# A change to a kernel

A Trainium2 kernel in raw Bass. Each change is traced through the code before it is run; then its result is given, and at the end why.

## The inputs

From the reference program:

~~~python
D_MODEL = 2048
BATCH = 1
SEQ = 256
DEPTH = 1
A_HEADS = 16
A_HEAD_DIM = 128
IDX_HEADS = 16
IDX_DIM = 64
INDEX_TOPK_MAX = 256
B_HEADS = 16
Q_LORA = 512
KV_LORA = 512
QK_NOPE = 128
QK_ROPE = 64
V_HEAD = 128
ROPE_THETA = 10000.0
D_FF = 5632
CONV_W = 3
PLE_DIM = 256
N_BRANCH = 2
Q_BLOCK = 128
DEEPNORM_ALPHA = (2.0 * DEPTH) ** 0.25
DEEPNORM_BETA = (8.0 * DEPTH) ** -0.25
LN_EPS = 1e-5
RMS_EPS = 1e-6
NEG = -1e30
SPLITS = (
    A_HEADS * A_HEAD_DIM,
    A_HEAD_DIM,
    A_HEAD_DIM,
    IDX_HEADS * IDX_DIM,
    IDX_DIM,
    IDX_HEADS,
    Q_LORA,
    KV_LORA,
    QK_ROPE,
    N_BRANCH * D_MODEL,
)
D_IN = sum(SPLITS)
kernel_name = "hybrid_dsa_mla_convffn_deepnorm_block"
_drawn_inputs = setup_inputs
def setup_inputs(seed: int = 0) -> dict:
    key = jax.random.key(seed)
    ks = jax.random.split(key, 24)
    f32 = jnp.float32
    nrm = lambda k, shape, fan_in, gain=1.0: jax.random.normal(k, shape, f32) * (gain * fan_in ** -0.5)
    L = DEPTH
    return {
        'x': jax.random.normal(ks[0], (BATCH, SEQ, D_MODEL), f32),
        'p': jax.random.normal(ks[1], (DEPTH, BATCH, SEQ, PLE_DIM), f32),
        'w_in': nrm(ks[2], (L, D_MODEL, D_IN), D_MODEL),
        'q_a_norm': 1.0 + 0.02 * jax.random.normal(ks[3], (L, Q_LORA), f32),
        'kv_a_norm': 1.0 + 0.02 * jax.random.normal(ks[4], (L, KV_LORA), f32),
        'w_uq': nrm(ks[5], (L, Q_LORA, B_HEADS, QK_NOPE + QK_ROPE), Q_LORA),
        'w_uk': nrm(ks[6], (L, KV_LORA, B_HEADS, QK_NOPE), KV_LORA),
        'w_uv': nrm(ks[7], (L, KV_LORA, B_HEADS, V_HEAD), KV_LORA),
        'w_branch_a': nrm(ks[8], (L, A_HEADS * A_HEAD_DIM, D_MODEL), A_HEADS * A_HEAD_DIM),
        'w_branch_b': nrm(ks[9], (L, B_HEADS * V_HEAD, D_MODEL), B_HEADS * V_HEAD),
        'w_o': nrm(ks[10], (L, D_MODEL, D_MODEL), D_MODEL, DEEPNORM_BETA),
        'ln1_g': 1.0 + 0.02 * jax.random.normal(ks[11], (L, D_MODEL), f32),
        'ln1_b': 0.02 * jax.random.normal(ks[12], (L, D_MODEL), f32),
        'w_up': nrm(ks[13], (L, D_MODEL, 2 * D_FF), D_MODEL),
        'conv_w': nrm(ks[14], (L, CONV_W, 2 * D_FF), CONV_W),
        'conv_b': 0.02 * jax.random.normal(ks[15], (L, 2 * D_FF), f32),
        'w_down': nrm(ks[16], (L, D_FF, D_MODEL), D_FF, DEEPNORM_BETA),
        'w_pg': nrm(ks[17], (L, D_MODEL, D_MODEL), D_MODEL),
        'b_pg': 0.02 * jax.random.normal(ks[18], (L, D_MODEL), f32),
        'w_pe': nrm(ks[19], (L, PLE_DIM, D_MODEL), PLE_DIM),
        'ln2_g': 1.0 + 0.02 * jax.random.normal(ks[20], (L, D_MODEL), f32),
        'ln2_b': 0.02 * jax.random.normal(ks[21], (L, D_MODEL), f32),
    }
def setup_inputs(seed=0):
    import zlib
    import numpy as np
    out = dict(_drawn_inputs(seed))
    spreads = {}
    factors = {'q_a_norm': 8.0,
     'kv_a_norm': 8.0,
     'ln1_g': 3.007,
     'ln1_b': 2.985,
     'conv_b': 7.559,
     'b_pg': 64.0,
     'ln2_g': 8.28,
     'ln2_b': 7.958}
    for name, (base, spread) in spreads.items():
        noise = np.random.default_rng([zlib.crc32(name.encode()), seed]).standard_normal(out[name].shape)
        drawn = base * np.exp(spread * noise) if base else spread * noise
        out[name] = __import__('jax').numpy.asarray(drawn.astype(out[name].dtype))
    for name, factor in factors.items():
        out[name] = (out[name] * factor).astype(out[name].dtype)
    return out
~~~

## The kernel

This version passes the check below. Parts that the changes do not touch are left out, as marked.

~~~python
from contextlib import ExitStack
import numpy as np
import concourse.bass as bass
from concourse import mybir
F32 = mybir.dt.float32
F32R = mybir.dt.float32r
ALU = mybir.AluOpType
ACT = mybir.ActivationFunctionType
AX_X = mybir.AxisListType.X
P = 128
S = 256
D = 2048
HEADS = 16
HD = 128
ROPE = 64
LORA = 512
TOPK = 64
FF = 5632
PLE = 256
ALPHA = 2.0 ** 0.25
LN_EPS = 1e-5
RMS_EPS = 1e-6
NEG = -1e30
SCALE_A = HD ** -0.5
SCALE_B = (HD + ROPE) ** -0.5
RING = 4
TURNS = (2, 3)
AHEAD = 3
BLK = 8
UNIT = BLK * P
DT = D // P
FT = FF // P
LT = LORA // P
N_FEAT = 20
T_KIDX, T_WIDX, T_KA, T_VA, T_QIDX, T_CQ, T_CKV = 0, 1, 2, 3, 4, 12, 16
SC = P + S
BLOCKS = ((0, 0, P), (1, P, S))
U_FEAT, U_QA, U_UQ, U_UK, U_UV = 2 * N_FEAT, 2 * DT, 12, 8, 8
U_GATE, U_BRANCH, U_O, U_PLE, U_PG, U_UP = 4 * DT, 4 * DT, 2 * DT, 4, 2 * DT, 4 * FT
U_DOWN_TILE = -(-FT // BLK)
DOWN_LAST = FT - (U_DOWN_TILE - 1) * BLK
U_BEFORE_DOWN = U_FEAT + U_QA + U_UQ + U_UK + U_UV + U_GATE + U_BRANCH + U_O + U_PLE + U_PG + U_UP
U_ALL = U_BEFORE_DOWN + U_DOWN_TILE * DT
C_CONV = 0
C_SLOPE = C_CONV + 8 * FT
C_LN1G = C_SLOPE + HEADS
C_LN1B = C_LN1G + DT
C_LN2G = C_LN1B + DT
C_LN2B = C_LN2G + DT
C_BPG = C_LN2B + DT
C_QN = C_BPG + DT
C_KVN = C_QN + LT
C_EPS = C_KVN + LT
N_PAR = C_EPS + 3
K_IDENT, K_MEAN = 0, P
K_STAY = 2 * P
K_COS, K_SIN, K_ROT, K_DUP, K_DUPROT = 0, S, 2 * S, 2 * S + P, 2 * S + 2 * P
K_EARLY = 2 * S + 3 * P
FIRST_LOADS = (("x", 0), ("w", 0), ("x", 1), ("x", 2), ("w", 1), ("x", 3), ("w", 2), ("w", AHEAD))
GRAN = 2
NG = DT // GRAN
LN_DVE, LN_POOL = range(0, 4), range(4, NG)
class Count:
    def __init__(self, start=0):
        self.base, self.k = start, 0
    @property
    def value(self):
        return self.base + self.k
    def add(self, n=1):
        self.k += n
def repeat(eng, times, body, *counts):
    starts = [c.value for c, _ in counts]
    with eng.Fori(0, times) as i:
        for (c, n), s in zip(counts, starts):
            c.base, c.k = i * n + s, 0
        body(i)
        assert all(c.k == n for c, n in counts), [(c.k, n) for c, n in counts]
    for (c, n), s in zip(counts, starts):
        c.base, c.k = s + times * n, 0
def hybrid_block(nc, stream, x_t, p_t, params, consts_stay, consts_early, masks, out):
    with ExitStack() as ctx:
        def sb(name, shape, dt=F32):
            return ctx.enter_context(nc.sbuf_tensor(name, shape, dt))
        def overlay(*items):
            with ExitStack() as phase:
                return [phase.enter_context(nc.sbuf_tensor(n, s, d)) for n, s, d in items]
        def gap(name, kib):
            return (name, [P, kib * 256], F32)
# ... lines 89 to 124 left out
        res, _, ple = overlay(("res", [P, DT, S], F32), gap("g5", 95), ("ple", [P, DT, S], F32))
# ... lines 126 to 130 left out
        bank = [ctx.enter_context(nc.psum_tensor(f"bank{i}", [P, 2 * S], F32)) for i in range(8)]
        def sem(name):
            return ctx.enter_context(nc.semaphore(name))
# ... lines 134 to 157 left out
        res_tile, sq_done, ln_mm, ln_msq, ln_mean, ln_var, ln_std, ln_rstd = (sem(n) for n in (
            "res_tile", "sq_done", "ln_mm", "ln_msq", "ln_mean", "ln_var", "ln_std", "ln_rstd"))
        ln_scaled, ln_pool, out_dve, out_act = (sem(n) for n in ("ln_scaled", "ln_pool", "out_dve", "out_act"))
        x1_hi, x1_lo, x1_kept = (sem(n) for n in ("x1_hi", "x1_lo", "x1_kept"))
        ple_read = sem("ple_read")
# ... lines 163 to 165 left out
        dve_step = sem("dve_step")
        out_done = sem("out_done")
        def chunk(g):
            return res[:, GRAN * g:GRAN * g + GRAN]
        def over_tiles(v):
            return v[:].rearrange("p (o s) -> p o s", o=1).to_broadcast([P, GRAN, S])
        def ple_bank(s, k):
            return bank[2 + (2 * s + k) % 6]
        block = ctx.enter_context(nc.Block())
        @block.sync
        def _(sp):
# ... lines 177 to 181 left out
            def load_four(i):
                for s in range(RING):
                    sp.wait_ge(lo_done, i * RING + (s - RING + 1))
                    sp.dma_start(raw[:, s], stream[i * RING + s]).then_inc(loaded[s], 16)
# ... lines 186 to 201 left out
            for n in range(NG):
                g = n // 2 + n % 2 * len(LN_DVE)
                if g in LN_DVE:
                    sp.wait_ge(out_dve, GRAN * (g + 1))
                else:
# ... lines 207 to 211 left out
        def _(pe):
            U, T = Count(), Count()
            pe.sem_inc(mm_done, 1)
            pe.sem_inc(idx_mm, 1)
            pe.sem_inc(sc_b, 1)
            pe.sem_inc(pv_mm, 1)
            def block_mm(s, c, b, x, first, last):
                w = slice(c * P, c * P + P)
                pe.matmul(bank[b][:], w_hi[:, s, w], x, start=first, stop=False)
                return pe.matmul(bank[b][:, S:2 * S], w_lo[:, s, w], x[:, 0:S], start=False, stop=last)
            def take_unit():
                pe.wait_ge(lo_done, U.value + 1)
            def take_bank(users=2, ahead=0):
                pe.wait_ge(bank_free, T.value + (3 - users + ahead))
            def unit_of_tile(s, b, x, k0, n=BLK, first=False, last=False, need=None, ahead=0):
                take_unit()
                if first:
                    take_bank(ahead=ahead)
                for c in range(n):
                    if need:
                        need(k0 + c)
                    ins = block_mm(s, c, b, x[:, k0 + c], first and c == 0, last and c == n - 1)
                ins.then_inc(mm_done, 1)
                U.add()
                if last:
                    T.add()
            def two_tiles(xs, before=None, needs=(None, None)):
                def body(i):
                    for s in range(4):
                        if before and s % 2 == 0:
                            before(i)
                        unit_of_tile(s, s // 2, xs[s // 2], BLK * (s % 2), first=s % 2 == 0,
                                     last=s % 2 == 1, need=needs[s // 2])
                return body
            def by_turns(xs, needs):
                def body(i):
                    for s in range(4):
                        unit_of_tile(s, s % 2, xs[s % 2], BLK * (s // 2), first=s < 2, last=s >= 2,
                                     need=needs[s % 2], ahead=s % 2)
                return body
            def each(sem_, n):
                def need(k):
                    if k % n == 0:
                        pe.wait_ge(sem_, k // n + 1)
                return need
            def outputs(n):
                def need(k):
                    if k % 2 == 0 and n == 1 and k >= BLK:
                        pe.wait_ge(o_lo_pool, (k - BLK) // 2 + 1)
                    elif k % 2 == 0:
                        pe.wait_ge(o_lo, k // 2 + 1 + 4 * (k // BLK) + 4 * n)
                return need
            STD = ((U, 4), (T, 2))
            x2 = (x_hl, x_hl)
            def tiles_split(sem_, start=0):
                def need(k):
                    if DT - 4 <= k < DT:
                        pe.wait_ge(sem_, k + 1 + start)
                    elif k % 4 == 0:
                        pe.wait_ge(sem_, k + 4 + start)
                return need
            def tiles_of_unit(x, k0, nk, per, after=None):
                def body(i):
                    for s in range(4):
# ... lines 276 to 286 left out
                return body
            two_tiles(x2, needs=(each(x_lo, 4), None))(0)
            repeat(pe, N_FEAT // 2 - 1, two_tiles(x2), *STD)
            pe.wait_ge(kc_in, 16)
# ... lines 291 to 299 left out
            J = Count()
            def indexer(i):
                pe.wait_ge(qi_staged, J.value + 1)
                pe.wait_ge(relu_done, 2 * J.value + 2)
                for q, c0, nk in BLOCKS:
                    for b in range(2):
                        h = slice(ROPE * b, ROPE * b + ROPE)
                        key = feat[h, T_KIDX if b == 0 else T_WIDX]
                        ins = pe.matmul(bank[4 + b][:, c0:c0 + nk], qi_st[h, q * P:q * P + P],
                                        key[:, 0:nk], start=True, stop=True)
                ins.then_inc(idx_mm, 1)
                J.add()
# ... lines 312 to 323 left out
            J = Count()
            def rotate(i, s):
                pe.wait_ge(rot_done, J.value + 1)
                pe.matmul(bank[4 + s % 2][:, 0:S], ke[:, K_ROT:K_ROT + P],
                          qp[:, i * 4 + s], start=True, stop=True).then_inc(rot_mm, 1)
                J.add()
# ... lines 330 to 386 left out
            def norm_sums(w):
                for n in range(2):
                    pe.wait_ge(bank_free, T.value + 1 + n)
                    pe.wait_ge(row_added[n], (DT - 1) * (w + 1) + 2)
                    pe.matmul(bank[n][:, 0:S], mean_of, rows[:, n], start=True, stop=False)
                for n, (done, last) in enumerate(((res_tile, res[:, DT - 1]), (sq_done, sq[:, 1]))):
                    pe.wait_ge(done, DT * (w + 1))
                    pe.matmul(bank[n][:, 0:S], mean_of, last, start=False, stop=True).then_inc(ln_mm, 1)
            def embedding_unit(s):
                take_unit()
                for t in range(4):
                    o = ple_bank(s, t // 2)[:, t % 2 * S:t % 2 * S + S]
                    for k in range(2):
                        w = slice((t * 2 + k) * P, (t * 2 + k + 1) * P)
                        pe.matmul(o, w_hi[:, s, w], p_hl[:, k, 0:S], start=k == 0, stop=False)
                        pe.matmul(o, w_hi[:, s, w], p_hl[:, k, S:2 * S], start=False, stop=False)
                        ins = pe.matmul(o, w_lo[:, s, w], p_hl[:, k, 0:S], start=False, stop=k == 1)
                ins.then_inc(mm_done, 1)
                U.add()
            repeat(pe, DT // 2, by_turns((m_hl, m_hl), needs=(tiles_split(m_lo), None)), *STD)
            pe.wait_ge(p_lo, 1)
            embedding_unit(0)
# ... lines 409 to 412 left out
            embedding_unit(3)
            repeat(pe, DT // 2, by_turns((x1_hl, x1_hl), needs=(each(x1_lo, GRAN), None)), *STD)
            repeat(pe, FT, two_tiles((x1_hl, x1_hl)), *STD)
            def down(i):
                for s in range(2 * U_DOWN_TILE):
                    t, c = divmod(s, U_DOWN_TILE)
                    lastu = c == U_DOWN_TILE - 1
                    unit_of_tile(s % RING, t, act_hl, c * BLK, DOWN_LAST if lastu else BLK,
                                 first=c == 0, last=lastu, need=tiles_split(act_lo, 1) if t == 0 else None)
            repeat(pe, DT // 2, down, (U, 2 * U_DOWN_TILE), (T, 2))
            norm_sums(1)
        @block.scalar
        def _(act):
            U, T = Count(), Count()
            act.sem_inc(relu_done, 2)
            act.sem_inc(gate_th, 2)
            def split_hi(s, n=UNIT):
                v, turn = (s + AHEAD) % RING, (s + AHEAD) // RING
                act.wait_ge(loaded[v], (U.value - s) * (16 // RING) + 16 * (turn + 1))
                act.wait_ge(mm_done, U.value + 1)
                act.activation(w_hi[:, v, 0:n], raw[:, v, 0:n], ACT.Copy).then_inc(hi_done, 1)
            def read_half(b, scale=1.0):
                act.wait_ge(mm_done, U.value + 1)
                act.wait_ge(bank_free, T.value + 1)
                act.activation(half[:, b % 2], bank[b][:, 0:S], ACT.Copy, scale=scale).then_inc(half_done, 1)
                T.add()
            def two_tiles(scale=1.0, before=None, after=None, ends=(1, 3)):
                def body(i):
                    for s in range(4):
                        split_hi(s)
                        U.add()
                        if s % 2 and before:
                            before(i)
                        if s in ends:
                            read_half(ends.index(s), scale)
                            if after:
                                after(i, ends.index(s))
                return body
            def tiles_of_unit(per, after=None):
                def body(i):
                    for s in range(4):
                        split_hi(s)
                        U.add()
                        for t in range(per):
                            read_half((2 + s * per + t) % 4)
                        if after:
                            after(s)
                return body
            STD = ((U, 4), (T, 2))
# ... lines 462 to 473 left out
            J = Count()
            def indexer(i):
                act.wait_ge(idx_mm, J.value + 2)
                for b in range(2):
                    act.wait_ge(idx_used, 2 * J.value + 1 + b)
                    act.activation(rel[:, b], bank[4 + b][:, 0:SC], ACT.Relu).then_inc(relu_done, 1)
                J.add()
            repeat(act, 4, two_tiles(before=indexer), *STD, (J, 2))
            act.wait_ge(par_in, 16)
            for n in range(2):
                act.wait_ge(rms_mm, n + 1)
                k = SCALE_B ** 2 if n == 0 else 1.0
                e = C_EPS + (2 if n == 0 else 1)
                act.activation(c_std[:, n], bank[6 + n][:, 0:S], ACT.Sqrt, scale=D / (LORA * k),
                               bias=par[:, e:e + 1]).then_inc(rms_std, 1)
            for n, t in enumerate((T_CQ, T_CKV)):
# ... lines 490 to 493 left out
            R = Count()
            def read_rotation(s):
                act.wait_ge(rot_mm, R.value + 1)
                act.wait_ge(rot_done, R.value + 1)
                act.activation(tmp[:, s % 2], bank[4 + s % 2][:, 0:S], ACT.Copy).then_inc(rot_read, 1)
                R.add()
            repeat(act, U_UQ // 4, tiles_of_unit(2), (U, 4), (T, 8))
            repeat(act, U_UK // 4, tiles_of_unit(2, after=read_rotation), (U, 4), (T, 8), (R, 4))
            def values(i):
                for s in range(4):
                    split_hi(s)
                    U.add()
                    act.wait_ge(mm_done, U.value + 1)
                    act.activation(v_mla[:, :, bass.ds(i * (4 * S) + s * S, S)],
                                   bank[s % 2][:].rearrange("p (b n) -> p b n", b=2), ACT.Copy
                                   ).then_inc(bank_free, 1)
                    T.add()
# ... lines 511 to 513 left out
            def heads(i):
                for par_ in range(2):
# ... lines 516 to 529 left out
                    act.wait_ge(bank_free, T.value + 2)
                    act.activation(gate[:, i * 4 + 2 * par_], tmp[:, 0], ACT.Tanh, scale=0.5).then_inc(gate_th, 1)
                    split_hi(3)
                    U.add()
# ... lines 534 to 537 left out
                    act.wait_ge(bank_free, T.value + 2)
                    act.activation(gate[:, i * 4 + 2 * par_ + 1], tmp[:, 1], ACT.Tanh, scale=0.5
                                   ).then_inc(gate_th, 1)
                    Hd.add()
# ... lines 542 to 554 left out
            N, A = Count(), Count()
            def squares(i, b):
                act.wait_ge(res_tile, N.value + 1)
                act.wait_ge(row_added[1], A.value + 1)
                A.add()
                act.activation(sq[:, b], res[:, i * 2 + b], ACT.Square).then_inc(sq_done, 1)
                N.add()
            def bring_sqrt_table():
                act.activation(eps_std[:], par[:, C_EPS:C_EPS + 1], ACT.Sqrt)
            def norm(w):
                act.wait_ge(ln_mean, w + 1)
                act.activation(var[:], mean[:], ACT.Square).then_inc(ln_msq, 1)
                act.wait_ge(ln_var, w + 1)
                act.activation(rstd[:], rstd[:], ACT.Sqrt, bias=par[:, C_EPS:C_EPS + 1]).then_inc(ln_std, 1)
# ... lines 569 to 572 left out
            def next_unit(s):
                split_hi(s)
                U.add()
            def keep_embedding(s):
                act.wait_ge(mm_done, first_ple + s + 2)
                for k in range(2):
                    act.activation(ple[:, 4 * s + 2 * k:4 * s + 2 * k + 2],
                                   ple_bank(s, k)[:].rearrange("p (t s) -> p t s", t=2), ACT.Copy
                                   ).then_inc(ple_read, 1)
            def x1_high(g):
                if g in LN_DVE:
                    act.wait_ge(ln_scaled, g + 1)
                    for t in range(GRAN * g, GRAN * g + GRAN):
                        act.activation(x1_hl[:, t, 0:S], res[:, t], ACT.Identity,
                                       bias=par[:, C_LN1B + t:C_LN1B + t + 1]).then_inc(x1_hi, 1)
                else:
                    act.wait_ge(ln_pool, g - LN_POOL[0] + 1)
                    t = slice(GRAN * g, GRAN * g + GRAN)
                    act.activation(x1_hl[:, t, 0:S], res[:, t], ACT.Copy).then_inc(x1_hi, GRAN)
# ... lines 592 to 607 left out
            G = Count()
            def pg_sigmoid(i, b):
                if b == 0:
                    return
                for b in range(2):
                    act.wait_ge(bank_free, T.value + 1 + b)
                    act.activation(tmp[:, b], tmp[:, b], ACT.Tanh, scale=0.5,
                                   bias=par[:, bass.ds(i * 2 + (C_BPG + b), 1)]).then_inc(pg_th, 1)
                for b in range(2):
                    act.wait_ge(pg_th, G.value + 1)
                    act.activation(tmp[:, b], tmp[:, b], ACT.Copy, scale=0.5, bias=0.5).then_inc(pg_sig, 1)
                    G.add()
            repeat(act, DT // 2, two_tiles(after=pg_sigmoid, ends=TURNS), *STD, (G, 2))
            J = Count()
            def silu_tanh(i, b):
                if b == 1:
                    act.wait_ge(cv_done, 2 * J.value + 1)
                    act.wait_ge(cv_free, J.value + 1)
                    act.activation(th[:], cv[:, 0], ACT.Tanh, scale=0.5).then_inc(th_done, 1)
                    act.wait_ge(th_done, J.value + 1)
                    act.activation(sig[:], th[:], ACT.Copy, bias=0.5, scale=0.5).then_inc(sig_done, 1)
                    J.add()
            repeat(act, FT, two_tiles(after=silu_tanh), *STD, (J, 1))
            def down(final):
                def body(i):
                    n_s = 2 * U_DOWN_TILE
                    for s in range(n_s):
                        if not (final and s + AHEAD >= n_s):
                            split_hi_down(s)
                        U.add()
                        if s % U_DOWN_TILE == U_DOWN_TILE - 1:
                            read_half(s // U_DOWN_TILE)
                            squares(i, s // U_DOWN_TILE)
                return body
            def split_hi_down(s):
                n = DOWN_LAST if (s + AHEAD) % U_DOWN_TILE == U_DOWN_TILE - 1 else BLK
                v, turn = (s + AHEAD) % RING, (s + AHEAD) // RING
                act.wait_ge(loaded[v], (U.value - s) * (16 // RING) + 16 * (turn + 1))
                act.wait_ge(mm_done, U.value + 1)
                act.activation(w_hi[:, v, 0:n * P], raw[:, v, 0:n * P], ACT.Copy).then_inc(hi_done, 1)
# ... lines 648 to 651 left out
            for g in LN_POOL:
                act.wait_ge(ln_pool, len(LN_POOL) + g - LN_POOL[0] + 1)
                for t in range(GRAN * g, GRAN * g + GRAN):
                    act.activation(res[:, t], res[:, t], ACT.Identity, scale=par[:, C_LN2G + t:C_LN2G + t + 1],
                                   bias=par[:, C_LN2B + t:C_LN2B + t + 1]).then_inc(out_act, 1)
        @block.vector
        def _(dve):
            U, T, H, V = Count(), Count(), Count(), Count()
            dve.sem_inc(bank_free, 2)
            dve.sem_inc(idx_used, 2)
            dve.sem_inc(rot_done, 2)
            dve.sem_inc(o_out, 2)
            def step(ins):
                ins.then_inc(dve_step, 1)
                V.add()
            def steps_done():
                dve.wait_ge(dve_step, V.value)
            def sub(o, a, b):
                return dve.tensor_tensor(o, a, b, ALU.subtract)
            def stt(o, a, s, b, op0, op1):
                return dve.scalar_tensor_tensor(out=o, in0=a, scalar=s, in1=b, op0=op0, op1=op1)
            def f32(ap):
                return ap.bitcast(F32)
            def split_lo(s, n=UNIT):
                v = (s + AHEAD) % RING
                dve.wait_ge(hi_done, U.value + (AHEAD + 1))
                sub(w_lo[:, v, 0:n], raw[:, v, 0:n], f32(w_hi[:, v, 0:n])).then_inc(lo_done, 1)
            def add_half(b, o, scale=1.0):
                dve.wait_ge(half_done, H.value + 1)
                stt(o, bank[b][:, S:2 * S], scale, half[:, b % 2], ALU.mult, ALU.add).then_inc(bank_free, 1)
                H.add()
                T.add()
            def tile_done():
                dve.wait_ge(bank_free, T.value + 2)
            def two_tiles(take, ends=(1, 3)):
                def body(i):
                    for s in range(4):
                        split_lo(s)
                        U.add()
                        if s in ends:
                            take(i, ends.index(s))
                return body
            STD = ((U, 4), (T, 2), (H, 2))
# ... lines 695 to 711 left out
            dve.wait_ge(bank_free, 2 + 4)
            step(dve.tensor_scalar(ka_s[:], feat[:, T_KA], SCALE_A, None, ALU.mult))
            steps_done()
            dve.sem_inc(pre_read, 1)
            step(dve.tensor_tensor(kpe[:], kpe[:], tmp[:, 0], ALU.add))
            steps_done()
            dve.sem_inc(pre_read, 1)
            J = Count()
            def q_and_indexer(i, b):
                add_half(b, qa[:, i * 2 + b])
                for e in range(2):
                    dve.wait_ge(relu_done, 2 * J.value + 3 + e)
                    dve.wait_ge(idx_used, 2 * J.value + 2 + e)
                    for q, c0, nk in BLOCKS:
                        ins = stt(score[:, c0:c0 + nk], rel[:, e, c0:c0 + nk],
                                  wix[:, q, bass.ds(i * 4 + (2 * b + e), 1)],
                                  score[:, c0:c0 + nk], ALU.mult, ALU.add)
                    ins.then_inc(idx_used, 1)
                J.add()
            repeat(dve, 4, two_tiles(q_and_indexer), *STD, (J, 2))
            dve.wait_ge(par_in, 16)
            def latent_norm(n):
                t = (T_CQ, T_CKV)[n]
                dve.wait_ge(rms_std, n + 1)
                step(dve.reciprocal(c_std[:, n], c_std[:, n]))
                steps_done()
                for k in range(LT):
                    g = (C_QN, C_KVN)[n] + k
                    stt(feat[:, t + k], feat[:, t + k], par[:, g:g + 1], c_std[:, n], ALU.mult, ALU.mult
                        ).then_inc(rms_n, 1)
            def latent_split(n):
                t, k = (T_CQ, T_CKV)[n], slice(LT * n, LT * n + LT)
                dve.wait_ge(rms_hi, n + 1)
                sub(c_hl[:, k, S:2 * S], feat[:, t:t + LT], f32(c_hl[:, k, 0:S])).then_inc(rms_lo, 1)
            latent_norm(0)
            step(dve.tensor_scalar(par[:, C_BPG:C_BPG + DT], par[:, C_BPG:C_BPG + DT], 0.5, None, ALU.mult))
            dve.wait_ge(caus_in, 16)
            dve.wait_ge(idx_used, 2 + HEADS)
            step(dve.tensor_tensor(score[:], score[:], caus[:], ALU.add))
            steps_done()
            step(dve.tensor_copy(work[:], score[:]))
            def topk_round():
                for q, c0, nk in BLOCKS:
                    steps_done()
                    dve.memset(spare[:], 0.0)
                    step(dve.max(top8[:, q], work[:, c0:c0 + nk]))
                    steps_done()
                    dve.memset(spare[:], 0.0)
                    step(dve.match_replace(out=work[:, c0:c0 + nk], in_to_replace=top8[:, q],
                                           in_values=work[:, c0:c0 + nk], imm_value=-3e38))
            def q_and_topk(first):
                def take(i, b):
                    add_half(b, qa[:, i * 2 + (DT // 2 + 2 * first + b)])
                    topk_round()
                return take
            two_tiles(q_and_topk(0))(0)
            latent_norm(1)
            two_tiles(q_and_topk(1))(0)
            latent_split(0)
            two_tiles(q_and_topk(2))(0)
            latent_split(1)
            two_tiles(q_and_topk(3))(0)
            gt, eq = rel[:, 0], rel[:, 1]
            def select(part):
                steps_done()
                if part == 0:
                    for q, c0, nk in BLOCKS:
                        c = slice(c0, c0 + nk)
                        step(dve.tensor_scalar(gt[:, c], score[:, c], top8[:, q, 7:8], None, ALU.is_gt))
                        step(dve.tensor_scalar(eq[:, c], score[:, c], top8[:, q, 7:8], None, ALU.is_equal))
                elif part == 1:
                    for q, c0, nk in BLOCKS:
                        c = slice(c0, c0 + nk)
                        step(dve.tensor_reduce(cnt[:, q:q + 1], gt[:, c], AX_X, ALU.add))
                        step(dve.tensor_tensor_scan(work[:, c], eq[:, c], eq[:, c], 0.0, ALU.add, ALU.max))
                elif part == 2:
                    step(dve.tensor_scalar(cnt[:], cnt[:], -1.0, float(TOPK), ALU.mult, ALU.add))
                    steps_done()
                    for q, c0, nk in BLOCKS:
                        c = slice(c0, c0 + nk)
                        step(stt(work[:, c], work[:, c], cnt[:, q:q + 1], eq[:, c], ALU.is_le, ALU.mult))
                else:
                    step(dve.tensor_tensor(work[:], work[:], gt, ALU.add))
                    steps_done()
                    step(dve.tensor_scalar(work[:], work[:], -1.0, -NEG, ALU.add, ALU.mult))
                    steps_done()
                    step(dve.tensor_tensor(madd[:], work[:], caus[:], ALU.add))
            R = Count()
            def rope_sum(j, b):
                dve.wait_ge(rot_mul, 2 * R.value + 2)
                dve.tensor_tensor(qp[:, j], qp[:, j], tmp[:, b], ALU.add).then_inc(rot_done, 1)
                R.add()
            def latent_tiles(base, rope, between=None):
                def body(i):
                    for s in range(4):
                        split_lo(s)
                        U.add()
                        if rope and s:
                            rope_sum(i * 4 + (s - 1), (s - 1) % 2)
                        for t in range(2):
                            add_half((2 * s + t + 2) % 4, qk[:, i * 8 + (base + 2 * s + t)])
                        if between:
                            between(s)
                    if rope:
                        rope_sum(i * 4 + 3, 1)
                return body
            latent_tiles(0, False, select)(0)
            steps_done()
            repeat(dve, U_UQ // 4 - 1, latent_tiles(8, False), (U, 4), (T, 8), (H, 8))
            repeat(dve, U_UK // 4, latent_tiles(24, True), (U, 4), (T, 8), (H, 8), (R, 4))
            def values(i):
                for s in range(4):
                    split_lo(s)
                    U.add()
                    T.add()
            repeat(dve, U_UV // 4, values, (U, 4), (T, 4))
            Hd = Count()
            dve.wait_ge(dist_in, 16)
            def gate_tile(b):
                dve.wait_ge(gate_th, G.value + 1)
                add_half(b, tmp[:, b])
                G.add()
            G = Count()
            def heads(i):
                for par_ in range(2):
                    h = Hd.value
                    split_lo(0)
                    U.add()
                    step(stt(bias[:], dist[:], par[:, bass.ds(i * 2 + (C_SLOPE + par_), 1)], madd[:],
                             ALU.mult, ALU.add))
                    steps_done()
                    dve.wait_ge(sc_a, h + 1)
                    step(dve.tensor_tensor(prob[:, 0], bank[2][:, 0:SC], bias[:], ALU.add))
                    dve.wait_ge(sc_b, h + 2)
                    step(dve.tensor_tensor(prob[:, 1], bank[3][:, 0:SC], caus[:], ALU.add))
                    steps_done()
                    for q, c0, nk in BLOCKS:
                        dve.tensor_reduce(nmx[:, :, q], prob[:, :, c0:c0 + nk], AX_X, ALU.max, negate=True
                                          ).then_inc(nmx_ready, 1)
                    split_lo(1)
                    U.add()
                    dve.wait_ge(exp_done, 4 * h + 4)
                    step(dve.reciprocal(rsm[:], sm[:]))
                    steps_done()
                    for m in range(2):
                        for q, c0, nk in BLOCKS:
                            c = 2 * m + q
                            dve.tensor_scalar(prob[:, m, c0:c0 + nk], prob[:, m, c0:c0 + nk],
                                              rsm[:, c:c + 1], None, ALU.mult).then_inc(prob_ready, 1)
                    gate_tile(0)
                    split_lo(2)
                    U.add()
                    dve.wait_ge(tr_mm, h + 1)
                    dve.wait_ge(pv_mm, h + 1)
                    dve.tensor_copy(prob_t[:, 1], bank[5][:, 0:SC]).then_inc(pt_b, 1)
                    split_lo(3)
                    U.add()
                    gate_tile(1)
                    dve.wait_ge(pv_mm, h + 2)
                    step(dve.tensor_scalar(qa[:, i * 2 + par_], bank[6 + par_][:, 0:S], 1.0, None, ALU.mult))
                    steps_done()
                    dve.tensor_scalar(qn[:, i * 2 + par_], bank[6 + par_][:, S:2 * S], 1.0, None, ALU.mult
                                      ).then_inc(o_out, 1)
                    Hd.add()
            repeat(dve, HEADS // 2, heads, (U, 8), (T, 4), (H, 4), (Hd, 2), (G, 4), (V, 10))
            n = 0
            dve.wait_ge(o_out, HEADS + 2)
            for src, dst, k0 in branch_inputs[0:3]:
                for k in range(k0, k0 + BLK, 2):
                    n += 1
                    dve.wait_ge(o_hi, n)
                    sub(dst[:, k:k + 2, S:2 * S], src[:, k:k + 2], f32(dst[:, k:k + 2, 0:S])).then_inc(o_lo, 1)
            dve.wait_ge(gate_th, 2 + 2 * DT)
            def split_tile(hl, j, v, done):
                step(dve.tensor_scalar(hl[:, j, 0:S], v, 1.0, None, ALU.mult))
                steps_done()
                sub(hl[:, j, S:2 * S], v, f32(hl[:, j, 0:S])).then_inc(done, 1)
            def gated(i, b):
                add_half(b, tmp[:, b], 0.5)
                tile_done()
                step(stt(tmp[:, b], gate[:, i * 2 + b], 1.0, tmp[:, b], ALU.add, ALU.mult))
                if b:
                    steps_done()
                    step(dve.tensor_tensor(merged[:], tmp[:, 0], tmp[:, 1], ALU.add))
                    steps_done()
                    split_tile(m_hl, i, merged[:], m_lo)
            repeat(dve, DT, two_tiles(gated, TURNS), *STD, (V, 4))
            dve.wait_ge(m_lo, DT)
            def norm(w):
                dve.wait_ge(ln_mm, 2 * w + 1)
                dve.tensor_copy(mean[:], bank[0][:, 0:S]).then_inc(ln_mean, 1)
                dve.wait_ge(ln_msq, w + 1)
                dve.wait_ge(ln_mm, 2 * w + 2)
                step(dve.tensor_tensor(var[:], bank[1][:, 0:S], var[:], ALU.subtract))
                steps_done()
                dve.tensor_scalar(rstd[:], var[:], 0.0, None, ALU.max).then_inc(ln_var, 1)
                dve.wait_ge(ln_mean, w + 1)
                centre(0)
                dve.wait_ge(ln_std, w + 1)
                step(dve.reciprocal(rstd[:], rstd[:]))
                steps_done()
                dve.sem_inc(ln_rstd, 1)
                for g in LN_DVE[1:]:
                    centre(g)
            def centre(g):
                step(sub(chunk(g), chunk(g), over_tiles(mean)))
            def scale(g, c_g):
                for t in range(GRAN * g, GRAN * g + GRAN):
                    step(stt(res[:, t], res[:, t], par[:, c_g + t:c_g + t + 1], rstd[:], ALU.mult, ALU.mult))
                steps_done()
            def x1_split(g):
                dve.wait_ge(x1_hi, GRAN * (g + 1))
                if g in LN_DVE:
                    for t in range(GRAN * g, GRAN * g + GRAN):
                        ins = stt(x1_hl[:, t, S:2 * S], res[:, t], par[:, C_LN1B + t:C_LN1B + t + 1],
                                  f32(x1_hl[:, t, 0:S]), ALU.add, ALU.subtract)
                else:
                    t = slice(GRAN * g, GRAN * g + GRAN)
                    ins = sub(x1_hl[:, t, S:2 * S], res[:, t], f32(x1_hl[:, t, 0:S]))
                ins.then_inc(x1_lo, 1)
            def next_unit(s):
                split_lo(s)
                U.add()
            def residual(i, b):
                add_half(b, tmp[:, b])
                tile_done()
                dve.wait_ge(res_in, 16)
                stt(res[:, i * 2 + b], res[:, i * 2 + b], ALPHA, tmp[:, b], ALU.mult, ALU.add).then_inc(res_tile, 1)
            repeat(dve, DT // 2, two_tiles(residual, TURNS), *STD)
            first_ple = U.value
            norm(0)
            for g in range(NG):
                if g in LN_DVE:
                    scale(g, C_LN1G)
                    dve.sem_inc(ln_scaled, 1)
                if g in (0, 1, 3, 4):
                    next_unit(U.value - first_ple)
                if g:
                    x1_split(g - 1)
            x1_split(NG - 1)
            dve.wait_ge(ple_read, 8)
            dve.wait_ge(x1_kept, 1)
            G = Count()
            def embed(i, b):
                add_half(b, tmp[:, b])
                if b == 0:
                    return
                for b in range(2):
                    t = i * 2 + b
                    dve.wait_ge(pg_sig, G.value + 1)
                    G.add()
                    step(dve.tensor_tensor(tmp[:, b], tmp[:, b], ple[:, t], ALU.mult))
                for b in range(2):
                    t = i * 2 + b
                    steps_done()
                    step(stt(res[:, t], res[:, t], ALPHA, tmp[:, b], ALU.mult, ALU.add))
            repeat(dve, DT // 2, two_tiles(embed, TURNS), *STD, (G, 2), (V, 4))
            steps_done()
            J = Count()
            step(dve.memset(u[:, :, 0:2], 0.0))
            steps_done()
            def conv(i, b):
                w = [par[:, bass.ds(i * 8 + (C_CONV + 4 * b + k), 1)] for k in range(4)]
                add_half(b, u[:, b, 2:S + 2])
                tile_done()
                dve.wait_ge(cv_free, J.value + 1)
                step(dve.tensor_scalar(cv[:, b], u[:, b, 2:S + 2], w[2], w[3], ALU.mult, ALU.add))
                steps_done()
                step(stt(cv[:, b], u[:, b, 1:S + 1], w[1], cv[:, b], ALU.mult, ALU.add))
                steps_done()
                stt(cv[:, b], u[:, b, 0:S], w[0], cv[:, b], ALU.mult, ALU.add).then_inc(cv_done, 1)
                if b == 1:
                    J.add()
            repeat(dve, FT, two_tiles(conv), *STD, (J, 1), (V, 4))
            def down(final):
                def body(i):
                    n_s = 2 * U_DOWN_TILE
                    for s in range(n_s):
                        if not (final and s + AHEAD >= n_s):
                            last = (s + AHEAD) % U_DOWN_TILE == U_DOWN_TILE - 1
                            split_lo(s, (DOWN_LAST if last else BLK) * P)
                        U.add()
                        if s % U_DOWN_TILE == U_DOWN_TILE - 1:
                            b = s // U_DOWN_TILE
                            t = i * 2 + b
                            add_half(b, tmp[:, b])
                            tile_done()
                            dve.tensor_tensor(res[:, t], res[:, t], tmp[:, b], ALU.add).then_inc(res_tile, 1)
                return body
            repeat(dve, DT // 2 - 1, down(False), (U, 2 * U_DOWN_TILE), (T, 2), (H, 2))
            down(True)(DT // 2 - 1)
            norm(1)
            for g in LN_DVE:
                scale(g, C_LN2G)
                for t in range(GRAN * g, GRAN * g + GRAN):
                    dve.tensor_scalar(res[:, t], res[:, t], par[:, C_LN2B + t:C_LN2B + t + 1], None, ALU.add
                                      ).then_inc(out_dve, 1)
        @block.gpsimd
        def _(pool):
            pool.sem_inc(row_added[0], 2)
            pool.sem_inc(row_added[1], 2)
            pool.wait_ge(bank_free, 2 + 12)
            with pool.Fori(0, HEADS // 2) as j:
                pool.wait_ge(idx_mm, j + 1)
                pool.tensor_copy(qi_st[:], feat[:, j + T_QIDX]).then_inc(qi_staged, 1)
            V, R = Count(), Count()
            pool.wait_ge(ke_in, 16)
            def step(ins):
                ins.then_inc(pool_step, 1)
                V.add()
            def steps_done():
                pool.wait_ge(pool_step, V.value)
            def rope(i):
                for s in range(4):
                    j = i * 4 + s
                    pool.wait_ge(rot_read, R.value + 1)
                    pool.tensor_tensor(tmp[:, s % 2], tmp[:, s % 2], ke[:, K_SIN:K_SIN + S], ALU.mult
                                       ).then_inc(rot_mul, 1)
                    pool.tensor_tensor(qp[:, j], qp[:, j], ke[:, K_COS:K_COS + S], ALU.mult
                                       ).then_inc(rot_mul, 1)
                    R.add()
            repeat(pool, U_UK // 4, rope, (R, 4))
            pool.wait_ge(rot_done, 2 + 8)
            pool.wait_ge(bank_free, 2 + N_FEAT + DT + 40)
            with pool.Fori(0, HEADS // 2) as i:
                for par_ in range(2):
                    pool.wait_ge(sc_b, i * 2 + (par_ + 1))
                    if par_ == 0:
                        pool.tensor_copy(qp_st[:], qp[:, i])
                    pool.tensor_copy(qa_st[:], qa[:, i * 2 + par_])
                    pool.tensor_copy(qn_st[:], qn[:, i * 2 + par_]).then_inc(q_staged, 1)
                    pool.wait_ge(pv_mm, i * 2 + (par_ + 1))
                    pool.wait_ge(bank_free, 2 + N_FEAT + DT + 40 + U_UV)
                    pool.tensor_copy(v_st[:], v_mla[:, :, bass.ds(i * (2 * HD) + par_ * HD, HD)]
                                     ).then_inc(v_staged, 1)
            for n, k in enumerate(range(BLK, DT, 2)):
                pool.wait_ge(o_hi, 3 * (BLK // 2) + n + 1)
                pool.tensor_tensor(ob_hl[:, k:k + 2, S:2 * S], qn[:, k:k + 2], ob_hl[:, k:k + 2, 0:S].bitcast(F32),
                                   ALU.subtract).then_inc(o_lo_pool, 1)
            pool.wait_ge(p_hi, 1)
            pool.tensor_tensor(p_hl[:, :, S:2 * S], p_raw[:], p_hl[:, :, 0:S].bitcast(F32), ALU.subtract
                               ).then_inc(p_lo, 1)
            A = Count()
            def add_row(w, t, b):
                for n, (done, new) in enumerate(((res_tile, res[:, t]), (sq_done, sq[:, b]))):
                    pool.wait_ge(row_added[n], A.value + 2)
                    pool.wait_ge(done, A.value + 1 + w)
                    pool.tensor_tensor(rows[:, n], rows[:, n], new, ALU.add).then_inc(row_added[n], 1)
                A.add()
            def add_rows(w):
                def body(i):
                    for b in range(2):
                        add_row(w, i * 2 + b, b)
                repeat(pool, DT // 2 - 1, body, (A, 2))
                add_row(w, DT - 2, 0)
            def clear_rows():
                step(pool.memset(rows[:], 0.0))
                steps_done()
            def norm(w):
                pool.wait_ge(sq_done, DT * (w + 1))
                pool.wait_ge(ln_mean, w + 1)
                for c in LN_POOL:
                    step(pool.tensor_tensor(chunk(c), chunk(c), over_tiles(mean), ALU.subtract))
                steps_done()
                pool.wait_ge(ln_rstd, w + 1)
                for g in LN_POOL:
                    ins = pool.tensor_tensor(chunk(g), chunk(g), over_tiles(rstd), ALU.mult)
                    if w == 0:
                        step(ins)
                        steps_done()
                        for t in range(GRAN * g, GRAN * g + GRAN):
                            ins = pool.tensor_scalar(res[:, t], res[:, t], par[:, C_LN1G + t:C_LN1G + t + 1],
                                                     par[:, C_LN1B + t:C_LN1B + t + 1], ALU.mult, ALU.add)
                    ins.then_inc(ln_pool, 1)
            pool.wait_ge(m_lo, DT)
            clear_rows()
            add_rows(0)
            norm(0)
            for g in LN_DVE:
                pool.wait_ge(x1_lo, g + 1)
                for t in range(GRAN * g, GRAN * g + GRAN):
                    step(pool.tensor_scalar(res[:, t], res[:, t], 1.0, par[:, C_LN1B + t:C_LN1B + t + 1],
                                            ALU.mult, ALU.add))
            steps_done()
            pool.sem_inc(x1_kept, 1)
            J = Count()
            pool.sem_inc(cv_free, 1)
            pool.sem_inc(act_lo, 1)
            def activate(j):
                pool.wait_ge(act_lo, J.value + 1)
                pool.wait_ge(sig_done, J.value + 1)
                step(pool.tensor_tensor(av[:], sig[:], cv[:, 0], ALU.mult))
                pool.wait_ge(cv_done, 2 * J.value + 2)
                steps_done()
                step(pool.tensor_tensor(av[:], av[:], cv[:, 1], ALU.mult))
                steps_done()
                pool.sem_inc(cv_free, 1)
                step(pool.tensor_copy(act_hl[:, j, 0:S], av[:]))
                steps_done()
                pool.tensor_tensor(act_hl[:, j, S:2 * S], av[:], act_hl[:, j, 0:S].bitcast(F32), ALU.subtract
                                   ).then_inc(act_lo, 1)
                J.add()
            repeat(pool, FT, activate, (J, 1), (V, 3))
            clear_rows()
            add_rows(1)
            norm(1)
def feature_tiles(w_in):
    at = np.cumsum([0, HEADS * HD, HD, HD, HEADS * ROPE, ROPE, HEADS, LORA, LORA, ROPE, 2 * D])
    q_a, k_a, v_a, q_idx, k_idx, w_idx, c_q, c_kv, k_pe, gates = (
        w_in[:, a:b] for a, b in zip(at[:-1], at[1:]))
    pad = np.zeros((D, ROPE - HEADS), w_in.dtype)
    first = np.concatenate([k_idx, k_pe, w_idx, pad, k_idx, k_a, v_a, q_idx, c_q, c_kv], axis=1)
    return first, q_a, gates
def units_two_per_tile(w):
    n = w.shape[1] // P
    return w.reshape(2, BLK, P, n, P).transpose(3, 0, 2, 1, 4).reshape(2 * n, P, UNIT)
def units_by_turns(w):
    u = units_two_per_tile(w)
    return u.reshape(-1, 2, 2, P, UNIT).transpose(0, 2, 1, 3, 4).reshape(u.shape)
def units_of_tiles(w, per):
    k, n = w.shape[0] // P, w.shape[1] // P
    return w.reshape(k, P, n // per, per, P).transpose(2, 1, 3, 0, 4).reshape(n // per, P, UNIT)
def in_pairs(a, b):
    k = a.shape[0]
    return np.stack([a.reshape(k, -1, P), b.reshape(k, -1, P)], axis=2).reshape(k, -1)
def by_tile(v):
    return v.reshape(-1, P).T
def feature_major(a):
    return np.ascontiguousarray(a.T.reshape(-1, P, S).transpose(1, 0, 2))
def constants():
    t = np.arange(S)
    diff = t[:, None] - t[None, :]
    sc = np.concatenate([diff[0:P, 0:P], diff[P:S, 0:S]], axis=1)
    masks = np.stack([np.where(sc >= 0, 0.0, NEG), sc]).astype(np.float32)
    inv = np.float32(10000.0) ** (-np.arange(0, ROPE, 2, dtype=np.float32) / np.float32(ROPE))
    ang = inv[:, None] * t.astype(np.float32)[None, :]
    cos, sin = (np.tile(f(ang).astype(np.float32), (4, 1)) for f in (np.cos, np.sin))
    rot = np.zeros((P, P), np.float32)
# ... lines 1150 to 1163 left out
def kernel(**inputs):
# ... lines 1165 to 1182 left out
    assert stream.shape[0] == U_ALL
    conv = np.concatenate([w["conv_w"], w["conv_b"][None]])
    conv = conv.reshape(4, 2, FT, P).transpose(3, 2, 1, 0).reshape(P, -1)
    slopes = np.tile(-np.exp2(-8.0 * np.arange(1, HEADS + 1) / HEADS).astype(np.float32), (P, 1))
    eps = np.tile(np.array([LN_EPS, RMS_EPS, RMS_EPS / SCALE_B ** 2], np.float32), (P, 1))
# ... lines 1188 to 1196 left out
    args = [nc.dram_tensor(k, v.shape, F32, kind="ExternalInput").ap() for k, v in arrays.items()]
    args.append(nc.dram_tensor("out", (P, DT, S), F32, kind="ExternalOutput").ap())
# ... lines 1199 to 1203 left out
~~~

## The check

Each version is built for the chip and then run in the instruction-level simulator with its race detector on. The run must end, and the outputs must be finite and agree with the reference within bounds. A version can fail by a data race, a semaphore race, a deadlock, NaN or inf, wrong values, a read of memory that it has not written, or a refusal by the build. The simulator fills memory that was never written with NaN and refuses most reads of bytes that still belong to an earlier tile.

## Change 1, to the kernel above

~~~diff
--- before.py
+++ after.py
@@ -911,14 +911,16 @@
                 step(dve.reciprocal(rstd[:], rstd[:]))
                 steps_done()
                 dve.sem_inc(ln_rstd, 1)
-                for g in LN_DVE[1:]:
-                    centre(g)
             def centre(g):
                 step(sub(chunk(g), chunk(g), over_tiles(mean)))
-            def scale(g, c_g):
+            def scale(g, c_g, done=None):
                 for t in range(GRAN * g, GRAN * g + GRAN):
                     step(stt(res[:, t], res[:, t], par[:, c_g + t:c_g + t + 1], rstd[:], ALU.mult, ALU.mult))
                 steps_done()
+                if done:
+                    dve.sem_inc(done, 1)
+                if g + 1 in LN_DVE:
+                    centre(g + 1)
             def x1_split(g):
                 dve.wait_ge(x1_hi, GRAN * (g + 1))
                 if g in LN_DVE:
@@ -942,9 +944,8 @@
             norm(0)
             for g in range(NG):
                 if g in LN_DVE:
-                    scale(g, C_LN1G)
-                    dve.sem_inc(ln_scaled, 1)
-                if g in (0, 1, 3, 4):
+                    scale(g, C_LN1G, ln_scaled)
+                if g in (0, 1, 3, 5):
                     next_unit(U.value - first_ple)
                 if g:
                     x1_split(g - 1)
~~~

### Trace

1. The hunks, in order.
 - In `norm(w)`, the loop `for g in LN_DVE[1:]: centre(g)` is removed. It touches `res` chunks 1, 2 and 3, `mean`, and three increments of `dve_step`.
 - `scale` gains `done=None`. After its `steps_done()` it may increment `done`, and it then calls `centre(g + 1)` when `g + 1` is 1, 2 or 3. It touches `ln_scaled`, `dve_step`, `res` and `mean`.
 - In the first-norm loop, `scale(g, C_LN1G, ln_scaled)` replaces the call plus `dve.sem_inc(ln_scaled, 1)`. The fourth `next_unit` moves from g=4 to g=5. That touches `w_lo`, `raw`, `w_hi`, `hi_done` and `lo_done`.
 - The final loop `for g in LN_DVE: scale(g, C_LN2G)` is not edited, but it inherits the new `centre` call.

2. Chunk coverage. `chunk(g)` is `res[:, 2g:2g+2]`, and `LN_DVE` is 0..3. `norm` still runs `centre(0)`. `scale(0)` runs `centre(1)`, `scale(1)` runs `centre(2)`, `scale(2)` runs `centre(3)`, and `scale(3)` runs none because 4 is not in `LN_DVE`. Each chunk is centred once, in program order before its own scaling. The arithmetic is kept.

3. Is chunk 0 complete before `scale(0)`? `centre(0)` is a `step`. The reciprocal after it is also a `step`, and `steps_done()` follows with a count V that covers both. `scale(0)` then reads `res[:, 0]`, `res[:, 1]` and `rstd`, all complete. The wait closes this chunk.

4. Is chunk 1 complete before `scale(1)`? Take V = v after the reciprocal in `norm(0)`.
 - `scale(0)` issues two `stt` steps, so V = v+2. `steps_done()` waits for `dve_step` ≥ v+2.
 - `dve.sem_inc(ln_scaled, 1)` follows. `centre(1)` then issues `sub(chunk(1), chunk(1), over_tiles(mean))` with an increment to v+3, and nothing waits for v+3 there.
 - At g=0, `next_unit(0)` runs. Its `split_lo` does `dve.wait_ge(hi_done, U.value + (AHEAD + 1))`, then a subtraction into `w_lo`.
 - At g=1, `scale(1)` begins directly with `stt(res[:, 2], res[:, 2], ..., rstd[:], ...)`. It reads what `centre(1)` wrote. The next `steps_done()` comes only after both `stt` steps, at v+5.

 In the earlier text, centres 1, 2 and 3 were issued before `scale(0)`, so the `steps_done()` at the end of `scale(0)` covered all three before `scale(1)`. That cover is lost.

5. Could the `hi_done` wait order it indirectly? `hi_done` comes from the scalar engine's `split_hi`, which waits on `loaded[v]` and `mm_done`. `loaded[v]` depends on `lo_done`, and `mm_done` depends on matmuls that waited for `lo_done`. The `lo_done` increments that precede this point come from `split_lo` calls issued before `centre(1)`. The increment of `next_unit(0)`'s own `split_lo` comes after `centre(1)`, but no vector wait that depends on it stands before `scale(1)`. `ln_scaled` is raised before `centre(1)` is issued, so it carries nothing about it either. No path reaches the read.

6. Does being on one engine suffice? The Trainium skill's Vector engine page states that the DRAIN does not make a same-engine read-after-write safe: a semaphore is what orders it. It adds that, in its measurements, one intervening vector operation also removed the stale read, and `split_lo` is such an operation here. That is a remark about timing on the chip and supplies no increment and wait. Step 4's read has no ordering event for a race detector to find. The surrounding code puts a wait between every printed dependent pair: `steps_done()` between the reciprocal and its use, and `dve.wait_ge(ln_mean, w + 1)` even for `mean`, which this same engine copied.

7. The next trips. At g=1, `centre(2)` takes V to v+6. `next_unit(1)` and `x1_split(0)` follow. The latter waits for `x1_hi` ≥ 2, which the scalar engine reaches after `ln_scaled` ≥ 1, an event older than `centre(2)`. `scale(2)` then reads `res[:, 4]` without a wait for v+6. At g=2, `centre(3)` is followed by `x1_split(1)`, waiting for `x1_hi` ≥ 4, which depends on `ln_scaled` ≥ 2, raised before `centre(3)`. `scale(3)` reads `res[:, 6]` unordered. The same gap occurs three times.

8. The second norm. After `scale(0, C_LN2G)` come two `tensor_scalar` adds on `res[:, 0:2]`, each incrementing `out_dve`. `scale(1)` then reads chunk 1. The vector engine never waits on `out_dve`, so the same missing wait repeats for chunks 1, 2 and 3.

9. Does the moved `next_unit` deadlock? It is still called four times, with s = 0, 1, 2, 3, so `U` ends at the same value. The call with s=3 splits unit `first_ple`+6. It now follows `x1_split(3)`, which needs `x1_hi` ≥ 8 and hence `ln_scaled` ≥ 4, raised in `scale(3)` at g=3. The embedding matmuls need `lo_done` up to `first_ple`+4, and the split with s=0 (unit `first_ple`+3) supplies the last of these. Scalar lines 592 to 607 are left out, so its exact interleaving is not visible. From the printed waits, `split_hi(3)` needs `loaded[v]` for unit `first_ple`+6, whose buffer is freed by `lo_done` of unit `first_ple`+2, already done. No cycle shows in the printed waits.

10. Other engines on `res` and `mean`. The Pool engine centres and scales only chunks 4..7 in `norm`. Its later bias additions on chunk g wait for `x1_lo` ≥ g+1, after that chunk's scaling and split. The squares that read `res` are complete before `ln_mm` reaches its second value, which `norm` awaits before any later centre. `mean` is next written in `norm(1)`. The delayed centres bring no cross-engine overlap. `if done:` receives the semaphore handle; with `None` in the second norm it skips the increment, as before. `centre` is defined before `scale` is called.

11. Weighing. The count of steps, coverage and progress all hold. The fault met first is in `norm(0)`'s aftermath: `scale(1)` reads and rewrites `res[:, 2:4]` with no wait between it and `centre(1)`. It is present on every schedule, because the wait is absent from the instruction stream. Values may well come out right in time order, so the race detector is expected to object before any comparison of outputs. The forecast is a data race on `res`.

Verdict before the run: it fails with a data race (chance of passing: 7 in 100).

### Result

The version failed with a data race.

~~~text
RaceCondition: Single-core race (core 0)
READ(res) without proper synchronization with prior op WRITE(res) which is DVE instruction #889, but this READ is only synchronized with DVE instructions through #888.
Prior Instruction I-4424 : DVE TensorTensor out=[dt.float32@res_set+512:[[4096, 128], [1, 512]]] in=[dt.float32@res_set+512:[[4096, 128], [1, 512]], dt.float32@mean_set:[[256, 128], [0, 2], [1, 256]]] op=AluOpType.subtract  update:S[dve_step]++1
Current Instruction I-4427 : DVE TensorScalarPtr out=[dt.float32@res_set+512:[[4096, 128], [1, 256]]] in=[dt.float32@res_set+512:[[4096, 128], [1, 256]], dt.float32@par_set+370:[[459, 128], [1, 1]], dt.float32@rstd_set:[[256, 128], [1, 256]]] op0=AluOpType.mult reverse0=False op1=AluOpType.mult reverse1=False apply_transpose=False is_tensor_scalar_addr=False is_scalar_tensor_tensor=True is_tensor_tensor_scan=False negate_second_output=False  update:S[dve_step]++1
~~~

## Trying a fix

Step 4 found this fault. I-4424 is `centre(1)`, DVE instruction #889 on `res` at offset 512; I-4427 is `scale(1)`'s first read, synchronized only through #888. A wait at `scale`'s entry also closes steps 7 and 8, while centring stays delayed.

~~~diff
--- before.py
+++ after.py
@@ -915,4 +915,5 @@
                 step(sub(chunk(g), chunk(g), over_tiles(mean)))
             def scale(g, c_g, done=None):
+                steps_done()
                 for t in range(GRAN * g, GRAN * g + GRAN):
                     step(stt(res[:, t], res[:, t], par[:, c_g + t:c_g + t + 1], rstd[:], ALU.mult, ALU.mult))
~~~

At entry `steps_done()` waits for the count that includes the pending `centre(g)`, in both norms; at g=0 it is already satisfied. No increment or storage is added, and the wait depends only on vector instructions issued earlier. The remaining risk is the moved `next_unit`, whose counterpart in scalar lines 592 to 607 is unseen and could hide a deadlock. The printed dependencies show no cycle, so a pass is likely. Chance of passing: 92 in 100.

The patched version passed the check.

The run confirms that the entry wait removes the reported race, and that no other fault, the moved `next_unit` included, stops the check; the patched version was not run on a chip. The patch cures the fault, adding one redundant wait before `scale(0)` in each norm. It gives up only the overlap of a centre with the scaling of its own chunk. The wait could also stand before each `scale` call.

## Why change 1 failed

The rule that decides the case is the race detector's, and the Trainium skill's Vector engine page agrees with it: the DRAIN does not order a same-engine read after a write. Before the change, the `steps_done()` that closes `scale(0)` covered all the centres. That page also measured one intervening vector operation removing the stale read; `split_lo`, `x1_split` or the `C_LN2B` adds always intervene here, so harm on a chip is unclear.

The trace in hindsight. The forecast was right, by the right cause. Steps 4 and 5 decided it, and both hold. The counts v+2, v+3, v+5 and v+6 recount correctly.

Step 9 rested partly on left-out scalar lines. The patched version keeps the moved `next_unit` and passes, so the doubt about a deadlock is settled for the simulator. The pairs of step 7 and of step 8 were not reported by the failing run; the patched version orders them with the same added wait.

To carry over. When a DVE write is moved from before a counted wait to after it, recount which later `steps_done()` first covers it, and check that this wait, another one that cannot pass before the write is complete, or an explicit drain precedes the next read of those bytes, even on the same engine.
